# A change to a kernel

A Trainium2 kernel in Tile for eight cores. Each change is traced through the code before it is run; then its result is given, and at the end why.

## The inputs

From the reference program:

~~~python
D_MODEL = 1024
BATCH = 1
SEQ = 1024
DEPTH = 1
N_META = 16
CHUNK = 128
RET_HEADS = 4
RET_DK = 128
RET_DV = 128
DSA_HEADS = 8
DSA_DH = 64
IDX_HEADS = 8
IDX_DH = 64
TOPK_MAX = 256
D_FF = 4 * D_MODEL
N_BUCKETS = 32
MAX_DISTANCE = 128
ROPE_BASE = 10000.0
EPS = 1e-6
NEG = -1e30
RET_W = RET_HEADS * RET_DV
DSA_W = DSA_HEADS * DSA_DH
D_MIX = RET_W + DSA_W
COL_SIZES = (RET_HEADS * RET_DK, RET_HEADS * RET_DK, RET_W, RET_W,
             DSA_W, DSA_DH, DSA_DH, IDX_HEADS * IDX_DH, IDX_DH, IDX_HEADS)
D_IN = sum(COL_SIZES)
SPLIT_POINTS = tuple(int(v) for v in np.cumsum(COL_SIZES)[:-1])
kernel_name = "hymba_retention_dsa_hybrid"
_drawn_inputs = setup_float32
def setup_float32(seed: int = 0) -> dict:
    key = jax.random.key(0)
    ks = jax.random.split(key, 12)
    f32 = jnp.float32
    nrm = lambda k, s: jax.random.normal(k, s, dtype=f32)
    return {
        "x": nrm(ks[0], (BATCH, SEQ, D_MODEL)),
        "meta_tokens": nrm(ks[1], (N_META, D_MODEL)),
        "norm1_w": 1.0 + 0.02 * nrm(ks[2], (DEPTH, D_MODEL)),
        "w_in": nrm(ks[3], (DEPTH, D_MODEL, D_IN)) * D_MODEL ** -0.5,
        "ret_norm_w": 1.0 + 0.02 * nrm(ks[4], (DEPTH, RET_W)),
        "q_norm_w": 1.0 + 0.02 * nrm(ks[5], (DEPTH, DSA_DH)),
        "k_norm_w": 1.0 + 0.02 * nrm(ks[6], (DEPTH, DSA_DH)),
        "rel_bias": 0.5 * nrm(ks[7], (N_BUCKETS, DSA_HEADS)),
        "w_out": nrm(ks[8], (DEPTH, D_MIX, D_MODEL)) * D_MIX ** -0.5,
        "norm2_w": 1.0 + 0.02 * nrm(ks[9], (DEPTH, D_MODEL)),
        "w_ff1": nrm(ks[10], (DEPTH, D_MODEL, D_FF)) * D_MODEL ** -0.5,
        "w_ff2": nrm(ks[11], (DEPTH, D_FF, D_MODEL)) * D_FF ** -0.5,
    }
def setup_float32(seed=0):
    import zlib
    import numpy as np
    out = dict(_drawn_inputs(seed))
    spreads = {}
    factors = {'norm1_w': 2.797, 'ret_norm_w': 6.895, 'q_norm_w': 8.0, 'k_norm_w': 8.0, 'norm2_w': 3.298}
    for name, (base, spread) in spreads.items():
        noise = np.random.default_rng([zlib.crc32(name.encode()), seed]).standard_normal(out[name].shape)
        drawn = base * np.exp(spread * noise) if base else spread * noise
        out[name] = __import__('jax').numpy.asarray(drawn.astype(out[name].dtype))
    for name, factor in factors.items():
        out[name] = (out[name] * factor).astype(out[name].dtype)
    return out
def setup_inputs():
    return {k: jnp.asarray(v).astype(jnp.bfloat16) for k, v in setup_float32(0).items()}
~~~

## The kernel

This version passes the check below. Parts that the changes do not touch are left out, as marked.

~~~python
import math
import numpy as np
import ml_dtypes
from contextlib import ExitStack
from statistics import NormalDist
from concourse import mybir
import concourse.bass as bass
from concourse.libnrt import PhysicalAddress, get_dma_mask_from_physical, logical_to_physical_core_id
F32 = mybir.dt.float32
BF = mybir.dt.bfloat16
HF = mybir.dt.float16
ALU = mybir.AluOpType
ACT = mybir.ActivationFunctionType
AX = mybir.AxisListType
GROUPS = [list(range(8))]
NW = 11
NOUT = 2
NWARM = 8
EPS = 1e-6
NEG = -1e30
D1 = 0.2
DELTAS = (8.0, 3.5)
NB = 1168
bf = ml_dtypes.bfloat16
def input_shard_spec():
    return {"x": (None, ("core_a", "core_b", "hbm"), None)}
def _bucket(d):
    if d < 16:
        return max(d, 0)
    v = 16 + int(np.float32(np.log(np.float32(d) / np.float32(16)) / np.float32(math.log(8.0)) * np.float32(16)))
    return min(v, 31)
def _consts():
# ... lines 33 to 37 left out
    E = np.zeros((128, 128), f)
# ... lines 39 to 89 left out
def kernel(tc, ins, outs):
# ... lines 91 to 94 left out
    V, S_, G, T, SY = nc.vector, nc.scalar, nc.gpsimd, nc.tensor, nc.sync
    C = {k: nc.inline_tensor(v, "c_" + k) for k, v in _consts().items()}
    pid = nc.partition_id()
    SYNC = mybir.DependencyInfo(mybir.DependencyClass.Sync, mybir.DependencyReason.DATA)
    ET = mybir.EngineType
    def after(inst, *deps):
        for d in deps:
            tc.add_manual_dep(inst.ins, d.ins.name, SYNC)
        return inst
    with ExitStack() as es:
# ... lines 105 to 107 left out
        tp = es.enter_context(tc.sbuf_pool(name="tp", bufs=2))
        front = ExitStack()
        pa = es.enter_context(tc.psum_pool(name="pa", bufs=4))
        PS = {"pool": front.enter_context(tc.psum_pool(name="pf", bufs=4))}
        dp = es.enter_context(tc.tile_pool(name="dp", bufs=1, space=bass.MemoryType.DRAM))
        es.enter_context(tc.manual_schedule(engines={ET.PE, ET.Activation, ET.DVE, ET.Pool, ET.SP}))
        def big(shape=(128, 1024), dt=F32):
            return PS["pool"].tile(list(shape), dt, name="big", tag="big", bufs=2)
        def b1(shape, dt=F32):
            return pa.tile(shape, dt, name="b1", tag="b1", bufs=4)
        def f1(shape, dt=F32):
            return PS["pool"].tile(shape, dt, name="f1", tag="f1", bufs=4)
        def sb(name, shape, dt=BF):
            return cp.tile(shape, dt, name=name)
        def wtile(dt=BF):
            return wp.tile([128, 8, 512], dt, name="wt", tag="wt")
        def scr(dt=BF):
            return sp.tile([128, 16, 512], dt, name="scr", tag="scr", bufs=1)
        def f4(name):
            return sp.tile([128, 1040], F32, name=name, tag="f4", bufs=3)
        def b2(name, dt=BF):
            return sp.tile([128, NB], dt, name=name, tag="b2", bufs=4)
        def win(c0, n):
            return w_in[0, :, c0:c0 + n].rearrange("(k p) c -> p k c", p=128)
        S_.preload_act_table_set("natural_log_exp_and_others")
        xt = sb("xt", [128, 1024])
        SY.dma_start(out=xt[:], in_=x[0, :, :])
        ident = sb("ident", [128, 128])
        S_.dma_start(out=ident[:], in_=C["ci"][:, :])
        ident = ident[:]
# ... lines 138 to 172 left out
        def rstd_from(ss, n, p=128, m=1, name="r", bias=None, scale=-0.5):
            lnv = tp.tile([128, 8], F32, name="lnv", tag="lnv")
            o = tp.tile([128, 8], F32, name="rs" + name, tag="rs" + name, bufs=1)
            S_.activation(out=lnv[0:p, 0:m], in_=ss, func=ACT.Ln, bias=eps[0:p, 0:1] if bias is None else bias, scale=1.0 / n)
            S_.activation(out=o[0:p, 0:m], in_=lnv[0:p, 0:m], func=ACT.Exp, scale=scale)
            return o[0:p, 0:m]
        def bc4(ap, p=128):
            return ap.unsqueeze(2).broadcast_to([p, 4, 128])
        front_open = True
        def keep_warm(n):
            wps = f1([128, 512]) if front_open else b1([128, 512])
            for _ in range(n):
                T.matmul(wps[:], lhsT=warm[:, 0:128], rhs=warm[:], start=True, stop=True)
# ... lines 186 to 189 left out
        S_.activation(out=junk[:, 0:512], in_=xt[:, 0:512], func=ACT.Square, accum_out=ss[:, 0:1])
        V.tensor_tensor_reduce(out=junk2[:, 0:512], in0=xt[:, 512:1024], in1=xt[:, 512:1024], scale=1.0, scalar=0.0, op0=ALU.mult, op1=ALU.add, accum_out=ss[:, 1:2])
        V.tensor_scalar(out=ss[:, 2:3], in0=ss[:, 1:2], scalar1=1.0 / 1024, scalar2=EPS, op0=ALU.mult, op1=ALU.add)
        rx = rstd_from(ss[:, 0:1], 1024, name="x", bias=ss[:, 2:3])
        D = sb("D", [128, 128], HF)
        S_.activation(out=D[:], in_=ident, func=ACT.Copy, scale=rx)
# ... lines 196 to 198 left out
        V.tensor_copy(out=n1w[:], in_=vps[:])
        idh = sb("idh", [128, 128], HF)
        V.tensor_copy(out=idh[:], in_=ident)
# ... lines 202 to 208 left out
        V.tensor_tensor(out=uTb[:], in0=tps[1][:], in1=bc4(n1w[:, 4:8]), op=ALU.mult)
# ... lines 210 to 214 left out
        V.tensor_tensor_reduce(out=junk2[0:16, 0:1024], in0=mt, in1=mt, scale=1.0, scalar=0.0, op0=ALU.mult, op1=ALU.add, accum_out=ss[0:16, 3:4])
# ... lines 216 to 218 left out
        evk = sb("evk", [128, 8, 192], HF)
# ... lines 220 to 222 left out
        for i, k in enumerate((4, 5, 6, 7, 0, 1, 2, 3)):
            T.matmul(gI[:], lhsT=wik(k), rhs=uk(k), start=i == 0, stop=i == 7)
        pay_i = S_.copy(out=payi[:], in_=gI[:])
        with tc.collective(replica_groups=GROUPS, shared_outs=[evi[:]], sems=1) as cc:
            (recv,) = cc.sems
# ... lines 228 to 230 left out
        Dm = sb("Dm", [16, 16], HF)
        i_Dm = S_.activation(out=Dm[:], in_=ident[0:16, 0:16], func=ACT.Copy, scale=rm)
        gX = b1([128, 512])
        gA, gMt, smp = gX[:, 0:136], gX[:, 136:280], gX[:, 280:424]
        for k in range(8):
            T.matmul(gA[:, 128:136], lhsT=uk(k), rhs=wC[:, k, 64:72], start=k == 0, stop=k == 7)
        V.tensor_copy(out=iwt[:], in_=gA[:, 128:136])
        diag = sb("diag", [128, 8, 128], HF)
        for h in range(8):
            i_diag = V.tensor_scalar(out=diag[:, h, :], in0=ident, scalar1=iwt[:, h:h + 1], scalar2=None, op0=ALU.mult)
        iqp = f1([128, 4, 128])
        def iq_proj(j):
            for k in range(8):
                w = wB[:, k, j * 128:(j + 1) * 128]
                T.matmul(iqp[:, j, :], lhsT=w, rhs=uk(k), start=k == 0, stop=k == 7)
        wnb = sb("wnb", [128, 1024])
        for hf in range(2):
            ps = f1([128, 512])
            T.matmul(ps[:], lhsT=ones[:], rhs=n2row[:, hf * 512:(hf + 1) * 512], start=True, stop=True)
            S_.copy(out=wnb[:, hf * 512:(hf + 1) * 512], in_=ps[:])
        tpm = f1([128, 8, 16])
        for j in range(4):
            iq_proj(j)
        for k in range(8):
            T.matmul(tpm[:, k, :], lhsT=mt[:, k * 128:(k + 1) * 128], rhs=Dm[:], start=True, stop=True)
        V.tensor_tensor(out=uTm[:], in0=tpm[:], in1=n1w[:].unsqueeze(2).broadcast_to([128, 8, 16]), op=ALU.mult)
        iqT = sb("iqT", [128, 4, 128], HF)
        S_.activation(out=iqT[:], in_=iqp[:], func=ACT.Copy, scale=0.125)
        for k in range(8):
            T.matmul(gA[:, 0:128], lhsT=uk(k), rhs=wKV[:, k, :], start=k == 0, stop=k == 7)
# ... lines 261 to 263 left out
        for k in range(8):
            T.matmul(gMt[:, 128:144], lhsT=wik(k), rhs=uTm[:, k, :], start=k == 0, stop=k == 7)
        S_.activation(out=junk[:, 0:64], in_=gA[:, 0:64], func=ACT.Square, accum_out=kss[:, 0:1])
        S_.activation(out=junk[0:16, 0:64], in_=gM[:, 0:64], func=ACT.Square, accum_out=kss[0:16, 1:2])
        for a in range(2):
            V.tensor_copy(out=ikm[a * 64:a * 64 + 64, a, :], in_=gMt[a * 64:a * 64 + 64, 128:144])
        vp2 = b1([128, 14], BF)
        T.transpose(vp2[:], rows[:], ident[0:14, 0:14])
        wl = []
        for nm, c0 in (("dq", 2048), ("rk", 512)):
            wq[nm] = wtile()
            i = SY.dma_start(out=wq[nm][:], in_=win(c0, 512))
            if nm == "dq":
                after(i, i_Dm)
# ... lines 278 to 291 left out
            if nm == "rk":
                rot = sb("rot", [128, 256])
                SY.dma_start(out=rot[:], in_=C["rot"][bass.ds(pid * 128 + 16, 128), :])
            wl.append(i)
        def wload(src):
            t = wtile()
            i = SY.dma_start(out=t[:], in_=src.rearrange("(k p) c -> p k c", p=128))
            after(i, wl[-NOUT])
            wl.append(i)
            return t
        sm = smp[:, 0:128].rearrange("p (h m) -> p h m", h=8)
        scm = smp[:, 128:144]
        relum = sb("relum", [128, 8, 16], HF)
        rls = sp.tile([128, 16, 512], HF, name="rls", tag="scr", bufs=1)
# ... lines 306 to 312 left out
        def score(j, c):
            for h in (2 * j, 2 * j + 1):
                T.matmul(sc[c][:], lhsT=diag[:, h, :], rhs=relu[h][:, c * 512:(c + 1) * 512], start=h == 0, stop=h == 7)
        s = [[f1([128, 512]), f1([128, 512])] for _ in range(2)]
        for j in range(4):
            for c in range(2):
                for a in range(2):
                    T.matmul(s[c][a][:], lhsT=iqT[64 * a:64 * a + 64, j, :], rhs=evi[64 * a:64 * a + 64, 4 * c:4 * c + 4, :], start=True, stop=True)
                for a in range(2):
                    o, i_ = relu[2 * j + a][:, c * 512:(c + 1) * 512], s[c][a][:]
                    if a == 0 or (j == 1 and c == 1):
                        S_.activation(out=o, in_=i_, func=ACT.Relu)
                    else:
                        V.tensor_scalar(out=o, in0=i_, scalar1=0.0, scalar2=None, op0=ALU.max)
                if j:
                    score(j - 1, c)
                if (j, c) == (0, 0):
                    for jj in range(4):
                        T.matmul(sm[:, 2 * jj:2 * jj + 2, :], lhsT=iqT[:, jj, :], rhs=ikm[:], start=True, stop=True)
                    rk_ = rstd_from(kss[:], 64, m=2, name="k")
                    V.tensor_copy(out=vec[:], in_=vp2[:])
                    V.tensor_scalar(out=vec[:, 12:13], in0=vp2[:, 12:13], scalar1=0.125, scalar2=None, op0=ALU.mult)
                if (j, c) == (0, 1):
                    S_.copy(out=payk[:, 128:192], in_=gA[:, 64:128])
                    V.tensor_scalar(out=relum[:], in0=sm, scalar1=0.0, scalar2=None, op0=ALU.max)
                    V.tensor_scalar(out=kn2[:], in0=gA[:, 0:64].unsqueeze(1).broadcast_to([128, 2, 64]), scalar1=rk_[:, 0:1], scalar2=None, op0=ALU.mult)
                if (j, c) == (1, 0):
                    V.tensor_scalar(out=knm2[:], in0=gM[:, 0:64].unsqueeze(1).broadcast_to([16, 2, 64]), scalar1=rk_[0:16, 1:2], scalar2=None, op0=ALU.mult)
                    V.tensor_copy(out=vm[:], in_=gM[:, 64:128])
                if (j, c) == (1, 1):
# ... lines 343 to 346 left out
                if (j, c) == (2, 0):
                    V.tensor_scalar(out=knT[:], in0=kps[:, 128:144], scalar1=kg, scalar2=None, op0=ALU.mult)
        with tc.collective(replica_groups=GROUPS, shared_outs=[evk[:]], sems=1) as cc:
            (recv,) = cc.sems
            inc = cc.remote_dma_broadcast_einops(evk[:], payk[:], remote_sem=recv, repeat="R p f -> S p R f")
            cc.wait_inc(recv, inc, acquire=[evk[:]])
        def load_w(nm, c0, *deps):
            wq[nm] = wtile()
            i = after(SY.dma_start(out=wq[nm][:], in_=win(c0, 512)), *deps)
            wl.append(i)
        load_w("rv", 1024, pay_k)
        load_w("rq", 0)
# ... lines 359 to 364 left out
        kvbig = sp.tile([128, 15, 576], BF, name="kvall", tag="scr", bufs=1)
# ... lines 366 to 372 left out
        dqn = sb("dqn", [128, 8, 64], HF)
        def proj(nm):
            ps = b1([128, 512]) if nm == "rg" else f1([128, 512])
            for k in range(8):
                T.matmul(ps[:], lhsT=uk(k), rhs=wq[nm][:, k, :], start=k == 0, stop=k == 7)
            return ps[:]
        bias_d = dp.tile([8, NB], BF, name="bias_d")
        brow = b2("brow")[0:8, :]
        bps = []
        for c0 in range(0, NB, 512):
            n = min(512, NB - c0)
            ps = f1([8, 512])
            T.matmul(ps[:, 0:n], lhsT=rb[:], rhs=oh[:, c0:c0 + n], start=True, stop=True)
            S_.copy(out=brow[:, c0:c0 + n], in_=ps[:, 0:n])
        SY.dma_start(out=bias_d[:], in_=brow)
        load_w("rg", 1536)
        tbias = sb("tbias", [128, 8, 256])
        ap0 = bias_d[:, 784:784 + 256]
        SY.dma_start(out=tbias[:], in_=bass.AP(tensor=ap0.tensor, offset=ap0.offset, ap=[[1, 128], [NB, 8], [1, 256]]))
        dqp = proj("dq")
        p_k = proj("rk")
        p_v = proj("rv")
        pm = b1([16, 192])
        pm_k, pm_v = pm[:, 0:128], pm[:, 128:192]
# ... lines 397 to 404 left out
        V.bn_aggr(out=mv[:], in_=st6[:])
        sig = sb("sig", [128, 4], F32)
        S_.activation(out=sig[:, 0:1], in_=mv[:, 1:2], func=ACT.Ln, bias=eps[:, 1:2])
        S_.activation(out=sig[:, 1:2], in_=sig[:, 0:1], func=ACT.Exp, scale=0.5)
        S_.activation(out=dsq[:].rearrange("p h d -> p (h d)"), in_=dqp, func=ACT.Square)
        S_.copy(out=dqs[:].rearrange("p h d -> p (h d)"), in_=dqp)
        w = 32
        while w:
            o = dsq[:, :, 0:w] if w > 1 else qss[:].unsqueeze(2)
            G.tensor_tensor(out=o, in0=dsq[:, :, 0:w], in1=dsq[:, :, w:2 * w], op=ALU.add)
            w //= 2
        St = f4("St")
        for c in range(2):
            V.tensor_tensor(out=St[:, 16 + c * 512:16 + (c + 1) * 512], in0=sc[c][:], in1=zt[:, c * 512:(c + 1) * 512], op=ALU.add)
        V.tensor_copy(out=St[:, 0:16], in_=scm)
        nr = len(DELTAS) + 1
        TT = sb("TT", [128, nr, 2], F32)
        CC = sb("CC", [128, nr, 2], F32)
        mid = sb("mid", [128, 1], F32)
        sg = sig[:, 1:2]
        V.scalar_tensor_tensor(out=TT[:, 0, :], in0=zq[:, 0:2], scalar=sg, in1=mv[:, 0:1].broadcast_to([128, 2]), op0=ALU.mult, op1=ALU.add)
        lo0 = sb("lo0", [128, 1], F32)
        mnm = sb("mnm", [128, 1], F32)
        V.tensor_reduce(out=mnm[:], in_=scm, axis=AX.X, op=ALU.min)
        V.tensor_scalar(out=lo0[:], in0=sg, scalar1=-33.0, scalar2=mv[:, 0:1], op0=ALU.mult, op1=ALU.add)
        cj = b2("cj")[:, 0:1040]
        cj2 = b2("cj2")[:, 0:1040]
# ... lines 432 to 435 left out
        def kv_send(kvmp):
            def go():
                S_.copy(out=kvt[:, 512:576], in_=kvmp[:])
                (recv,) = kvcc.sems
                inc = kvcc.remote_dma_broadcast_einops(kvall, kvt[:], remote_sem=recv, repeat="R p f -> S p R f")
                kvcc.wait_inc(recv, inc, acquire=[kvall])
                kvcm.__exit__(None, None, None)
            return go
        def rotary(name, ps, p, c2, s2, pre=None, src=None):
            if src is None:
                src = tp.tile([128, 4, 128], BF, name="rsrc", tag="rsrc")
                S_.copy(out=src[0:p], in_=ps)
            if pre:
                pre()
            o = sb("rot_" + name, [p, 4, 128])
            t2 = tp.tile([128, 4, 128], BF, name="rt2", tag="rt2")
            G.tensor_tensor(out=o[:], in0=src[0:p], in1=c2, op=ALU.mult)
            G.tensor_tensor(out=t2[0:p, :, 0:64], in0=src[0:p, :, 64:128], in1=s2[:, :, 0:64], op=ALU.mult)
            G.tensor_tensor(out=t2[0:p, :, 64:128], in0=src[0:p, :, 0:64], in1=s2[:, :, 64:128], op=ALU.mult)
            G.tensor_tensor(out=o[:], in0=o[:], in1=t2[0:p], op=ALU.add)
            return o
        def hv(ps):
            return ps.rearrange("p (h d) -> p h d", h=4)
        R = {}
        vr = sb("vr", [128, 512])
        vrm = sb("vrm", [16, 64])
        gb = sb("gb", [128, 512])
        kvt = sb("kvt", [128, 576])
        kvs = sb("kvs", [128, 512])
        ge = sb("ge", [128, 512], F32)
        silu = sb("silu", [128, 512])
        kqT = sb("kqT", [128, 8, 128])
        yT = sb("yT", [128, 8, 128])
        rs = sb("rsT", [128, 4, 128])
        yr = sb("yr", [128, 512])
        def gate(i):
            if i == 0:
                S_.activation(out=ge[:], in_=ge[:], func=ACT.Exp, scale=-1.0, bias=eps[:, 2:3])
            if i == 1:
                S_.activation(out=ge[:], in_=ge[:], func=ACT.Ln, bias=1.0)
            if i == 2:
                S_.activation(out=silu[:], in_=ge[:], func=ACT.Exp, scale=-1.0)
                G.tensor_tensor(out=silu[:], in0=gb[:], in1=silu[:], op=ALU.mult)
        def slot_0():
            src = tp.tile([128, 4, 128], BF, name="rsrc", tag="rsrc")
            S_.copy(out=src[:], in_=hv(p_k))
            R["rq"] = rstd_from(qss[:], 64, m=8, name="q")
            G.tensor_tensor(out=dqn[:], in0=dqs[:], in1=R["rq"].unsqueeze(2).broadcast_to([128, 8, 64]), op=ALU.mult)
            R["k"] = rotary("k", None, 128, rot[:, 0:128].unsqueeze(1).broadcast_to([128, 4, 128]),
                            rot[:, 128:256].unsqueeze(1).broadcast_to([128, 4, 128]), src=src)
        kmr = sb("kmr", [16, 128])
        km, kmt = sb("km", [16, 128]), sb("kmt", [16, 128])
        def slot_1():
            for h in range(4):
                S_.activation(out=vr[:, h * 128:(h + 1) * 128], in_=p_v[:, h * 128:(h + 1) * 128], func=ACT.Copy, scale=zq[:, 8 + h:9 + h])
            S_.copy(out=kmr[:], in_=pm_k)
            S_.copy(out=vrm[:], in_=pm_v)
        def slot_2():
            S_.activation(out=Sp[:], in_=St[:], func=ACT.Identity, bias=nlo[:])
            G.tensor_tensor(out=km[:], in0=kmr[:], in1=rotm[:, 0], op=ALU.mult)
            for a in range(2):
                G.tensor_tensor(out=kmt[:, 64 * a:64 * a + 64], in0=kmr[:, 64 - 64 * a:128 - 64 * a], in1=rotm[:, 1, 64 * a:64 * a + 64], op=ALU.mult)
            G.tensor_tensor(out=km[:], in0=km[:], in1=kmt[:], op=ALU.add)
            R["p_q"] = proj("rq")
            qps = b1([128, 4, 128], HF)
            for j in range(4):
                T.transpose(qps[:, j, :], dqn[:, 2 * j:2 * j + 2, :].rearrange("p a d -> p (a d)"), idh[:])
            for a in range(2):
                rs_ = slice(64 * a, 64 * a + 64)
                S_.activation(out=qT[rs_, a:8:2, :], in_=qps[rs_], func=ACT.Copy, scale=qg[rs_])
            slot_m()
            p_g = proj("rg")
            src = tp.tile([128, 4, 128], BF, name="rsrc", tag="rsrc")
            S_.copy(out=src[:], in_=hv(R["p_q"]))
            kvp, kvmp = b1([128, 4, 128]), b1([128, 64])
            for h in range(4):
                T.matmul(kvp[:, h, :], lhsT=R["k"][:, h, :], rhs=vr[:, h * 128:(h + 1) * 128], start=True, stop=True)
            T.matmul(kvmp[:], lhsT=km[:], rhs=vrm[:], start=True, stop=True)
            S_.copy(out=kvt[:, 0:512], in_=kvp[:].rearrange("p h d -> p (h d)"))
            kv_send(kvmp)()
            R["ge"] = S_.activation(out=ge[:], in_=p_g, func=ACT.Relu, bias=eps[:, 2:3])
            S_.copy(out=gb[:], in_=p_g)
            gate(0)
            gate(1)
            R["q"] = rotary("q", None, 128, rot[:, 0:128].unsqueeze(1).broadcast_to([128, 4, 128]),
                            rot[:, 128:256].unsqueeze(1).broadcast_to([128, 4, 128]), src=src)
            G.tensor_tensor(out=vblk[:], in0=vd[:].unsqueeze(1).broadcast_to([128, 8, 64]), in1=bmask.unsqueeze(2).broadcast_to([128, 8, 64]), op=ALU.mult)
        vd = sb("vd", [128, 64])
        vblk = sb("vblk", [128, 8, 64])
        def ret1():
            ktp = b1([128, 8, 128], BF)
            for h in range(4):
                T.transpose(ktp[:, h, :], R["k"][:, h, :], ident)
            for h in range(4):
                T.transpose(ktp[:, 4 + h, :], R["q"][:, h, :], ident)
            V.tensor_copy(out=kqT[:], in_=ktp[:])
        def ret2():
            rsp = b1([128, 4, 128])
            for h in range(4):
                T.matmul(rsp[:, h, :], lhsT=kqT[:, h, :], rhs=kqT[:, 4 + h, :], start=True, stop=True)
            V.tensor_tensor(out=rs[:], in0=rsp[:], in1=tri.unsqueeze(1).broadcast_to([128, 4, 128]), op=ALU.mult)
        acc = [sb("acc", [128, 512], F32), ge]
        accb = sb("accb", [128, 512])
        def prev(j):
            return kvbig[:, bass.ds(pid + 6 - j, 1), 0:512].rearrange("p a c -> p (a c)")
        def state_pool():
            for j in range(4):
                i1 = kvall[:, :, 512:576] if j == 0 else acc[(j - 1) % 2][:].rearrange("p (a d) -> p a d", a=8)
                o = (acc[j % 2] if j < 3 else accb)[:].rearrange("p (a d) -> p a d", a=8)
                G.tensor_tensor(out=o, in0=prev(j).rearrange("p (a d) -> p a d", a=8), in1=i1, op=ALU.add)
        def retS():
            sps = b1([128, 512])
            for j in range(4, 7):
                T.matmul(sps[:], lhsT=ident, rhs=prev(j), start=j == 4, stop=False)
            T.matmul(sps[:], lhsT=ident, rhs=accb[:], start=False, stop=True)
            S_.copy(out=kvs[:], in_=sps[:])
        def ret3():
            rop = b1([128, 4, 128])
            for h in range(4):
                hs = slice(h * 128, (h + 1) * 128)
                T.matmul(rop[:, h, :], lhsT=rs[:, h, :], rhs=vr[:, hs], start=True, stop=False)
                T.matmul(rop[:, h, :], lhsT=kqT[:, 4 + h, :], rhs=kvs[:, hs], start=False, stop=True)
            rss = sb("rss", [128, 4], F32)
            for h in range(4):
                S_.activation(out=junk[:, 0:128], in_=rop[:, h, :], func=ACT.Square, scale=zq[:, 4 + h:5 + h], accum_out=rss[:, h:h + 1])
            R["rop"], R["rr"] = rop, rstd_from(rss[:], 128, m=4, name="ret")
        def ret3b():
            rr = R["rr"]
            V.tensor_tensor(out=rr, in0=rr, in1=zq[:, 4:8], op=ALU.mult)
            for h in range(4):
                hs = slice(h * 128, (h + 1) * 128)
                V.scalar_tensor_tensor(out=yr[:, hs], in0=R["rop"][:, h, :], scalar=rr[:, h:h + 1], in1=silu[:, hs], op0=ALU.mult, op1=ALU.mult)
        def ret4():
            ytp = b1([128, 4, 128], BF)
            for h in range(4):
                T.transpose(ytp[:, h, :], yr[:, h * 128:(h + 1) * 128], ident)
            V.tensor_tensor(out=yT[:, 0:4, :], in0=ytp[:], in1=bc4(rgw), op=ALU.mult)
        def slot_m():
            mvp = b1([128, 192])
            mbp = mvp[:, 0:128].rearrange("p (m h) -> p m h", m=16)
            for m in range(16):
                T.matmul(mbp[:, m, :], lhsT=ohm[:, m:m + 128], rhs=rb[:], start=True, stop=True)
            T.matmul(mvp[:, 128:192], lhsT=Em, rhs=vm[:], start=True, stop=True)
            S_.copy(out=mbias[:].rearrange("p h m -> p m h"), in_=mbp)
            S_.copy(out=vd[:], in_=mvp[:, 128:192])
        mbias = sb("mbias", [128, 8, 16])
        slots = {0: slot_0, 1: slot_1, 2: slot_2}
        for k in range(nr):
            V.tensor_scalar(out=cj, in0=St[:], scalar1=TT[:, k, 0:1], scalar2=0.0, op0=ALU.is_ge, op1=ALU.add, accum_out=CC[:, k, 0:1])
            S_.activation(out=cj2, in_=St[:], func=ACT.Sign, bias=TT[:, k, 1:2], scale=-1.0, accum_out=CC[:, k, 1:2])
            if k == 0:
                V.tensor_tensor(out=lo0[:], in0=lo0[:], in1=mnm[:], op=ALU.min)
                V.tensor_scalar(out=mid[:], in0=zq[:, 2:3], scalar1=sg, scalar2=mv[:, 0:1], op0=ALU.mult, op1=ALU.add)
                V.tensor_scalar(out=slope[:, 3:4], in0=sg, scalar1=2.0 * D1, scalar2=None, op0=ALU.mult)
                nlo = sb("nlo", [128, 1], F32)
                V.tensor_scalar(out=nlo[:], in0=lo0[:], scalar1=-1.0, scalar2=None, op0=ALU.mult)
            slots[k]()
            if k == nr - 1:
                break
            V.scalar_tensor_tensor(out=cs[:], in0=CC[:, k, 1:2], scalar=-0.5, in1=CC[:, k, 0:1], op0=ALU.mult, op1=ALU.add)
            if k == 0:
                V.scalar_tensor_tensor(out=slope[:, 0:1], in0=CC[:, k, 0:1], scalar=2.0, in1=cs[:], op0=ALU.mult, op1=ALU.subtract)
                V.scalar_tensor_tensor(out=base[:], in0=cs[:].broadcast_to([128, 2]), scalar=0.5, in1=pf[:, 18:20], op0=ALU.mult, op1=ALU.add)
                V.tensor_scalar(out=slope[:, 0:1], in0=slope[:, 0:1], scalar1=-520.0, scalar2=1.0, op0=ALU.add, op1=ALU.max)
                V.reciprocal(out=slope[:, 1:2], in_=slope[:, 0:1])
                V.tensor_tensor(out=slope[:, 0:1], in0=slope[:, 1:2], in1=slope[:, 3:4], op=ALU.mult)
                V.tensor_scalar(out=TT[:, 1, :], in0=base[:], scalar1=slope[:, 0:1], scalar2=mid[:], op0=ALU.mult, op1=ALU.add)
            else:
                V.scalar_tensor_tensor(out=base[:], in0=cs[:].broadcast_to([128, 2]), scalar=0.5, in1=pf[:, 18 + 2 * k:20 + 2 * k], op0=ALU.mult, op1=ALU.add)
                V.tensor_scalar(out=TT[:, k + 1, :], in0=base[:], scalar1=slope[:, 0:1], scalar2=TT[:, k, 0:1], op0=ALU.mult, op1=ALU.add)
        V.tensor_scalar(out=CC[:, :, 1], in0=CC[:, :, 1], scalar1=-0.5, scalar2=520.0, op0=ALU.mult, op1=ALU.add)
        tk = sb("tk", [128, 3, nr, 2], F32)
        V.tensor_scalar(out=tk[:, 0], in0=CC[:], scalar1=256.0, scalar2=1e30, op0=ALU.is_ge, op1=ALU.mult)
        V.tensor_scalar(out=tk[:, 1], in0=CC[:], scalar1=256.0, scalar2=NEG, op0=ALU.is_lt, op1=ALU.mult)
        V.tensor_tensor(out=tk[:, 0], in0=tk[:, 0], in1=TT[:], op=ALU.add)
        V.scalar_tensor_tensor(out=tk[:, 2], in0=CC[:], scalar=256.0, in1=CC[:], op0=ALU.is_lt, op1=ALU.mult)
        V.tensor_tensor(out=tk[:, 1], in0=tk[:, 1], in1=TT[:], op=ALU.add)
        hlc = sb("hlc", [128, 4], F32)
        V.tensor_reduce(out=hlc[:, 0:1], in_=tk[:, 0], axis=AX.XY, op=ALU.min)
        V.tensor_reduce(out=hlc[:, 1:2], in_=tk[:, 1], axis=AX.XY, op=ALU.max)
        V.tensor_reduce(out=hlc[:, 2:3], in_=tk[:, 2], axis=AX.XY, op=ALU.max)
        Y = f4("Y")
        V.scalar_tensor_tensor(out=Y[:], in0=St[:], scalar=hlc[:, 0:1], in1=Sp[:], op0=ALU.is_lt, op1=ALU.mult)
        V.tensor_scalar(out=hlc[:, 2:3], in0=hlc[:, 2:3], scalar1=-1.0, scalar2=255.0, op0=ALU.mult, op1=ALU.add)
        V.tensor_scalar(out=hlc[:, 1:2], in0=hlc[:, 1:2], scalar1=lo0[:], scalar2=0.0, op0=ALU.subtract, op1=ALU.max)
        m8 = sb("m8", [128, 8], F32)
        V.max(out=m8[:], in_=Y[:])
        oh8 = sb("oh8", [128, 8], F32)
        V.scalar_tensor_tensor(out=oh8[:], in0=pf[:, 24:32], scalar=hlc[:, 2:3], in1=m8[:], op0=ALU.is_equal, op1=ALU.mult, accum_out=hlc[:, 3:4])
        thr = sb("thr", [128, 1], F32)
        V.tensor_tensor(out=thr[:], in0=hlc[:, 1:2], in1=hlc[:, 3:4], op=ALU.max)
        M = sb("M", [128, 1040])
        V.tensor_scalar(out=M[:], in0=Sp[:], scalar1=thr[:], scalar2=NEG, op0=ALU.is_lt, op1=ALU.mult)
        front.close()
        PS["pool"] = es.enter_context(tc.psum_pool(name="pb", bufs=2))
        wo = [wload(w_out[0, :, hf * 512:(hf + 1) * 512]) for hf in range(2)]
        w1 = [wload(w_ff1[0, :, j * 512:(j + 1) * 512]) for j in range(8)]
        after(wl[7], R["ge"])
        w2 = {(hf, q): wload(w_ff2[0, q * 1024:(q + 1) * 1024, hf * 512:(hf + 1) * 512]) for hf in range(2) for q in range(4)}
        front_open = False
        Lm = b1([128, 8, 16])
        T.matmul(Lm[:], lhsT=anti, rhs=mbias[:], start=True, stop=False)
        for h in range(8):
            T.matmul(Lm[:, h, :], lhsT=qT[:, h, :], rhs=knT[:], start=False, stop=h == 7)
        Ms = sb("Ms", [128, 8, 16], F32)
        V.tensor_tensor(out=Ms[:], in0=Lm[:], in1=M[:, 0:16].unsqueeze(1).broadcast_to([128, 8, 16]), op=ALU.add)
        nmxm = sb("nmxm", [128, 8], F32)
        V.tensor_reduce(out=nmxm[:], in_=Ms[:], axis=AX.X, op=ALU.max, negate=True)
        nmx = sb("nmx", [128, 8], F32)
        sums = sb("sums", [128, 8], F32)
        def logits(h):
            L = big()
            for c in range(2):
                T.matmul(L[:, c * 512:(c + 1) * 512], lhsT=qT[:, h, :], rhs=evk[:, 4 * c:4 * c + 4, 0:128], start=True, stop=False)
            T.matmul(L[:, bass.ds(pid * 128, 128)], lhsT=anti, rhs=tbias[:, h, 128:256], start=False, stop=False)
            T.matmul(L[:, bass.ds(((pid + 7) % 8) * 128, 128)], lhsT=anti, rhs=tbias[:, h, 0:128], start=False, stop=False)
            for c in range(2):
                T.matmul(L[:, c * 512:c * 512 + 8], lhsT=ident, rhs=warm[:, 0:8], start=False, stop=True)
            Ls = f4("Ls")
            V.tensor_tensor_reduce(out=Ls[:, 0:1024], in0=L[:], in1=M[:, 16:1040], scale=-1.0, scalar=nmxm[:, h:h + 1], op0=ALU.add, op1=ALU.min, accum_out=nmx[:, h:h + 1])
            return Ls
        def expo(h, Ls):
            P = b2("P")
            S_.activation(out=P[:, 0:1024], in_=Ls[:, 0:1024], func=ACT.Exp, bias=nmx[:, h:h + 1], scale=-1.0, accum_out=sums[:, h:h + 1])
            return P
        def pv(h, P):
            n = 4 if h == 7 else 8
            PT = []
            for c0 in range(0, 8, n):
                ptp = b1([128, n, 128], BF)
                for c in range(n):
                    T.transpose(ptp[:, c, :], P[:, (c0 + c) * 128:(c0 + c + 1) * 128], ident)
                pt = tp.tile([128, n, 128], BF, name="PT%d" % n, tag="PT%d" % n)
                if (h in (2, 4, 6)) or (h == 7 and c0 == 0):
                    S_.copy(out=pt[:], in_=ptp[:])
                else:
                    V.tensor_copy(out=pt[:], in_=ptp[:])
                PT += [pt[:, c, :] for c in range(n)]
            return PT
        def pv2(h, PT):
            for c in range(8):
                T.matmul(ops[:, h, :], lhsT=PT[c], rhs=evk[:, c, 128:192], start=h == 0 and c == 0, stop=h == 7 and c == 7, skip_group_check=True)
        Ps, PTs = {}, {}
        LAG = 2
        for h in range(LAG):
            Ps[h] = expo(h, logits(h))
        keep_warm(4)
        ops = b1([128, 8, 64])
        rets = {0: ret1, 1: ret2, 4: retS, 5: ret3}
        Pm = sb("Pm", [128, 8, 16])
        PmT = sb("PmT", [128, 128])
        sm8 = sb("sm8", [128, 8], F32)
        rec = sb("rec", [128, 8], F32)
        odb = sb("odb", [128, 8, 64])
        def meta_keys(g):
            hs = slice(4 * g, 4 * g + 4)
            V.tensor_tensor(out=Ms[:, hs], in0=Ms[:, hs], in1=nmx[:, hs].unsqueeze(2).broadcast_to([128, 4, 16]), op=ALU.add)
            S_.activation(out=Pm[:, hs], in_=Ms[:, hs], func=ACT.Exp)
        def meta_keys2(g):
            hs = slice(4 * g, 4 * g + 4)
            pmp = b1([128, 128], BF)
            T.transpose(pmp[64 * g:64 * g + 64, :], Pm[:, hs].rearrange("p h m -> p (h m)"), ident)
            V.tensor_copy(out=PmT[64 * g:64 * g + 64, :], in_=pmp[64 * g:64 * g + 64, :])
            V.tensor_reduce(out=sm8[:, hs], in_=Pm[:, hs], axis=AX.X, op=ALU.add)
            T.matmul(ops[:, hs], lhsT=PmT[64 * g:64 * g + 64, :], rhs=vblk[64 * g:64 * g + 64, hs], start=False, stop=False, skip_group_check=True)
        def finish_heads(g):
            hs = slice(4 * g, 4 * g + 4)
            V.tensor_tensor(out=sums[:, hs], in0=sums[:, hs], in1=sm8[:, hs], op=ALU.add)
            V.reciprocal(out=rec[:, hs], in_=sums[:, hs])
            V.tensor_tensor(out=odb[:, hs], in0=ops[:, hs], in1=rec[:, hs].unsqueeze(2).broadcast_to([128, 4, 64]), op=ALU.mult)
        def finish_heads2(g):
            dtp = b1([128, 2, 128], BF)
            for j in range(2):
                T.transpose(dtp[:, j, :], odb[:, 4 * g + 2 * j:4 * g + 2 * j + 2, :].rearrange("p a d -> p (a d)"), ident)
            V.tensor_copy(out=yT[:, 4 + 2 * g:6 + 2 * g, :], in_=dtp[:])
        gate(2)
        state_pool()
        for h in range(7):
            if h + LAG < 8:
                Ls = logits(h + LAG)
            PTs[h] = pv(h, Ps[h])
            if h + LAG < 8:
                Ps[h + LAG] = expo(h + LAG, Ls)
            if h >= 1:
                pv2(h - 1, PTs[h - 1])
            if h in rets:
                rets[h]()
            if h == 2:
                meta_keys(0)
            if h == 5:
                meta_keys2(0)
            if h == 6:
                finish_heads(0)
                ret3b()
                meta_keys(1)
        hp = [big()[:, 0:512], big()[:, 0:512]]
        def wo_part(hf, k0, k1):
            for k in range(k0, k1):
                T.matmul(hp[hf], lhsT=yT[:, k, :], rhs=wo[hf][:, k, :], start=False, stop=k == 7)
        for hf in range(2):
            T.matmul(hp[hf], lhsT=ident, rhs=xt[:, hf * 512:(hf + 1) * 512], start=True, stop=False)
        finish_heads2(0)
        pv2(6, PTs[6])
        ret4()
        PTs[7] = pv(7, Ps[7])
        wo_part(0, 0, 4)
        meta_keys2(1)
        pv2(7, PTs[7])
        wo_part(1, 0, 4)
        wo_part(0, 4, 6)
        wo_part(1, 4, 6)
        finish_heads(1)
        finish_heads2(1)
        h2 = f4("h2")
        hb = b2("hb")
        for hf in range(2):
            wo_part(hf, 6, 8)
            V.tensor_tensor(out=hb[:, hf * 512:(hf + 1) * 512], in0=hp[hf], in1=wnb[:, hf * 512:(hf + 1) * 512], op=ALU.mult)
        u2T = [sb("u2Ta", [128, 4, 128]), sb("u2Tb", [128, 4, 128])]
        u2p = [b1([128, 4, 128], BF) for _ in range(2)]
        for hf in range(2):
            for k in range(4):
                T.transpose(u2p[hf][:, k, :], hb[:, (4 * hf + k) * 128:(4 * hf + k + 1) * 128], ident)
        S_.copy(out=u2T[0][:], in_=u2p[0][:])
        V.tensor_copy(out=u2T[1][:], in_=u2p[1][:])
        for hf in range(2):
            V.tensor_copy(out=h2[:, hf * 512:(hf + 1) * 512], in_=hp[hf])
        ss2 = sb("ss2", [128, 1], F32)
        junk3 = b2("junk3")
        h1t = scr()
        h1 = h1t[:, 0:8, :].rearrange("p k (a c) -> p (k a) c", a=4)
        for j in range(8):
            fp = b1([128, 4, 128])
            for m in range(4):
                for k in range(8):
                    T.matmul(fp[:, m, :], lhsT=w1[j][:, k, m * 128:(m + 1) * 128], rhs=u2T[k // 4][:, k % 4, :], start=k == 0, stop=k == 7)
            rl = tp.tile([128, 4, 128], BF, name="rl", tag="rl")
            S_.activation(out=rl[:], in_=fp[:], func=ACT.Relu)
            V.tensor_tensor(out=h1[:, 4 * j:4 * j + 4, :], in0=rl[:], in1=rl[:], op=ALU.mult)
            if j == 0:
                S_.activation(out=junk3[:, 0:1024], in_=h2[:, 0:1024], func=ACT.Square, accum_out=ss2[:])
                r2 = rstd_from(ss2[:], 1024, name="h2", scale=-1.0)
        ob = sb("ob", [128, 1024])
        pieces = ((0, 256), (256, 256), (512, 256), (768, 256))
        oalls = [wtile() for _ in pieces]
        oall = [o[:, :, 0:n] for o, (c0, n) in zip(oalls, pieces)]
        def piece(i):
            c0, n = pieces[i]
            op_ = b1([128, n])
            for a0, a1 in ((c0, min(c0 + n, 512)), (max(c0, 512), c0 + n)):
                if a0 >= a1:
                    continue
                hf = a0 // 512
                for k in range(32):
                    T.matmul(op_[:, a0 - c0:a1 - c0], lhsT=h1[:, k, :], rhs=w2[hf, k // 8][:, k % 8, a0 - hf * 512:a1 - hf * 512], start=k == 0, stop=k == 31)
            V.scalar_tensor_tensor(out=ob[:, c0:c0 + n], in0=op_[:], scalar=r2, in1=h2[:, c0:c0 + n], op0=ALU.mult, op1=ALU.add)
        for i in range(len(pieces)):
            piece(i)
        with tc.collective(replica_groups=GROUPS, shared_outs=oall, sems=4) as cc:
            for arm in tc.SwitchCoreId([mybir.EngineType.Pool, mybir.EngineType.SP]):
# ... lines 796 to 798 left out
                home = PhysicalAddress.from_phys(phys[0], node_id=arm.node_id_4)
                for i, (c0, n) in enumerate(pieces):
                    cc.remote_dma(oall[i][:, rank, :], ob[:, c0:c0 + n], remote_sem=cc.sems[i], pid=home.pnc,
                                  routing_id=home.rid, dma_engine_mask=get_dma_mask_from_physical(phys[rank], phys[0]))
                    if rank == 0:
                        cc.wait_inc(cc.sems[i], sum(bin(get_dma_mask_from_physical(p, phys[0])).count("1") for p in phys), acquire=[oall[i]])
                        SY.dma_start(out=out[0, :, c0:c0 + n].rearrange("(r p) f -> p r f", p=128), in_=oall[i])
~~~

## The check

Each version is built for the chip and then run in the instruction-level simulator with its race detector on. The run must end, and the outputs must be finite and agree with the reference within bounds. A version can fail by a data race, a semaphore race, a deadlock, NaN or inf, wrong values, a read of memory that it has not written, or a refusal by the build. The simulator fills memory that was never written with NaN and refuses most reads of bytes that still belong to an earlier tile. Tile gives a tile its slot at its first write; tiles of one tag take their slots in the order in which the code first writes them, while other ready work may be reordered; a deadlock over slots is found when the kernel is built.

## Change 1, to the kernel above

~~~diff
--- before.py
+++ after.py
@@ -503,16 +503,16 @@
             for a in range(2):
                 rs_ = slice(64 * a, 64 * a + 64)
                 S_.activation(out=qT[rs_, a:8:2, :], in_=qps[rs_], func=ACT.Copy, scale=qg[rs_])
-            slot_m()
-            p_g = proj("rg")
-            src = tp.tile([128, 4, 128], BF, name="rsrc", tag="rsrc")
-            S_.copy(out=src[:], in_=hv(R["p_q"]))
             kvp, kvmp = b1([128, 4, 128]), b1([128, 64])
             for h in range(4):
                 T.matmul(kvp[:, h, :], lhsT=R["k"][:, h, :], rhs=vr[:, h * 128:(h + 1) * 128], start=True, stop=True)
+            S_.copy(out=kvt[:, 0:512], in_=kvp[:].rearrange("p h d -> p (h d)"))
+            src = tp.tile([128, 4, 128], BF, name="rsrc", tag="rsrc")
+            S_.copy(out=src[:], in_=hv(R["p_q"]))
             T.matmul(kvmp[:], lhsT=km[:], rhs=vrm[:], start=True, stop=True)
-            S_.copy(out=kvt[:, 0:512], in_=kvp[:].rearrange("p h d -> p (h d)"))
             kv_send(kvmp)()
+            slot_m()
+            p_g = proj("rg")
             R["ge"] = S_.activation(out=ge[:], in_=p_g, func=ACT.Relu, bias=eps[:, 2:3])
             S_.copy(out=gb[:], in_=p_g)
             gate(0)
@@ -666,7 +666,7 @@
                 for c in range(n):
                     T.transpose(ptp[:, c, :], P[:, (c0 + c) * 128:(c0 + c + 1) * 128], ident)
                 pt = tp.tile([128, n, 128], BF, name="PT%d" % n, tag="PT%d" % n)
-                if (h in (2, 4, 6)) or (h == 7 and c0 == 0):
+                if (h in (2, 6)) or (h == 7 and c0 == 0):
                     S_.copy(out=pt[:], in_=ptp[:])
                 else:
                     V.tensor_copy(out=pt[:], in_=ptp[:])
@@ -674,7 +674,7 @@
             return PT
         def pv2(h, PT):
             for c in range(8):
-                T.matmul(ops[:, h, :], lhsT=PT[c], rhs=evk[:, c, 128:192], start=h == 0 and c == 0, stop=h == 7 and c == 7, skip_group_check=True)
+                T.matmul(ops[:, h, :], lhsT=PT[c], rhs=evk[:, c, 128:192], start=h == 0 and c == 0, stop=False, skip_group_check=True)
         Ps, PTs = {}, {}
         LAG = 2
         for h in range(LAG):
@@ -691,60 +691,77 @@
             hs = slice(4 * g, 4 * g + 4)
             V.tensor_tensor(out=Ms[:, hs], in0=Ms[:, hs], in1=nmx[:, hs].unsqueeze(2).broadcast_to([128, 4, 16]), op=ALU.add)
             S_.activation(out=Pm[:, hs], in_=Ms[:, hs], func=ACT.Exp)
-        def meta_keys2(g):
+        def finish_sums(g):
+            hs = slice(4 * g, 4 * g + 4)
+            V.tensor_reduce(out=sm8[:, hs], in_=Pm[:, hs], axis=AX.X, op=ALU.add)
+            V.tensor_tensor(out=sums[:, hs], in0=sums[:, hs], in1=sm8[:, hs], op=ALU.add)
+            V.reciprocal(out=rec[:, hs], in_=sums[:, hs])
+        def finish_heads(g):
+            hs = slice(4 * g, 4 * g + 4)
+            V.tensor_tensor(out=odb[:, hs], in0=ops[:, hs], in1=rec[:, hs].unsqueeze(2).broadcast_to([128, 4, 64]), op=ALU.mult)
+        def meta_t(g):
             hs = slice(4 * g, 4 * g + 4)
             pmp = b1([128, 128], BF)
             T.transpose(pmp[64 * g:64 * g + 64, :], Pm[:, hs].rearrange("p h m -> p (h m)"), ident)
             V.tensor_copy(out=PmT[64 * g:64 * g + 64, :], in_=pmp[64 * g:64 * g + 64, :])
-            V.tensor_reduce(out=sm8[:, hs], in_=Pm[:, hs], axis=AX.X, op=ALU.add)
-            T.matmul(ops[:, hs], lhsT=PmT[64 * g:64 * g + 64, :], rhs=vblk[64 * g:64 * g + 64, hs], start=False, stop=False, skip_group_check=True)
-        def finish_heads(g):
+        def meta_mm(g):
             hs = slice(4 * g, 4 * g + 4)
-            V.tensor_tensor(out=sums[:, hs], in0=sums[:, hs], in1=sm8[:, hs], op=ALU.add)
-            V.reciprocal(out=rec[:, hs], in_=sums[:, hs])
-            V.tensor_tensor(out=odb[:, hs], in0=ops[:, hs], in1=rec[:, hs].unsqueeze(2).broadcast_to([128, 4, 64]), op=ALU.mult)
+            T.matmul(ops[:, hs], lhsT=PmT[64 * g:64 * g + 64, :], rhs=vblk[64 * g:64 * g + 64, hs], start=False, stop=g == 1, skip_group_check=True)
         def finish_heads2(g):
             dtp = b1([128, 2, 128], BF)
             for j in range(2):
                 T.transpose(dtp[:, j, :], odb[:, 4 * g + 2 * j:4 * g + 2 * j + 2, :].rearrange("p a d -> p (a d)"), ident)
             V.tensor_copy(out=yT[:, 4 + 2 * g:6 + 2 * g, :], in_=dtp[:])
+        state_pool()
         gate(2)
-        state_pool()
-        for h in range(7):
+        hp = []
+        def wo_part(hf, k0, k1):
+            for k in range(k0, k1):
+                T.matmul(hp[hf], lhsT=yT[:, k, :], rhs=wo[hf][:, k, :], start=False, stop=k == 7)
+        def wo_x(hf):
+            hp.append(big()[:, 0:512])
+            T.matmul(hp[hf], lhsT=ident, rhs=xt[:, hf * 512:(hf + 1) * 512], start=True, stop=False)
+        for h in range(8):
             if h + LAG < 8:
                 Ls = logits(h + LAG)
+            if h == 6:
+                wo_x(0)
+            if h == 7:
+                wo_x(1)
+                pv2(6, PTs[6])
+                finish_heads2(0)
+                ret4()
             PTs[h] = pv(h, Ps[h])
             if h + LAG < 8:
                 Ps[h + LAG] = expo(h + LAG, Ls)
-            if h >= 1:
+            if 1 <= h < 7:
                 pv2(h - 1, PTs[h - 1])
-            if h in rets:
-                rets[h]()
+            if h == 0:
+                ret1()
+            if h == 1:
+                ret2()
             if h == 2:
                 meta_keys(0)
+            if h == 3:
+                retS()
+            if h == 4:
+                ret3()
+                meta_t(0)
+                finish_sums(0)
             if h == 5:
-                meta_keys2(0)
-            if h == 6:
+                meta_mm(0)
+                meta_keys(1)
                 finish_heads(0)
                 ret3b()
-                meta_keys(1)
-        hp = [big()[:, 0:512], big()[:, 0:512]]
-        def wo_part(hf, k0, k1):
-            for k in range(k0, k1):
-                T.matmul(hp[hf], lhsT=yT[:, k, :], rhs=wo[hf][:, k, :], start=False, stop=k == 7)
-        for hf in range(2):
-            T.matmul(hp[hf], lhsT=ident, rhs=xt[:, hf * 512:(hf + 1) * 512], start=True, stop=False)
-        finish_heads2(0)
-        pv2(6, PTs[6])
-        ret4()
-        PTs[7] = pv(7, Ps[7])
+        meta_t(1)
+        finish_sums(1)
         wo_part(0, 0, 4)
-        meta_keys2(1)
         pv2(7, PTs[7])
+        meta_mm(1)
+        finish_heads(1)
         wo_part(1, 0, 4)
         wo_part(0, 4, 6)
         wo_part(1, 4, 6)
-        finish_heads(1)
         finish_heads2(1)
         h2 = f4("h2")
         hb = b2("hb")
~~~

### Trace

1. Diff, hunk by hunk.
 - `slot_2`: `slot_m()` and `proj("rg")` move behind `kvp`, `kvmp` and `kv_send`. Touches tag `b1` (4 banks), tag `rsrc` (2), `kvt`, and the kv collective.
 - `pv`: head 4's `pt` copy goes from ScalarE to VectorE.
 - `pv2`: `stop=False` throughout; `meta_mm(1)` now carries `stop`.
 - `meta_keys2` and the old `finish_heads` are split into `meta_t`, `meta_mm`, `finish_sums`, `finish_heads` (`PmT`, `sm8`, `sums`, `rec`, `odb`, `ops`).
 - `state_pool()` now precedes `gate(2)` (`ge`, `acc`, `accb`, `silu`).
 - `hp` tiles (tag `big`, 2 slots) are first written at h=6 and h=7; the loop runs to 8; `ret1`..`ret4`, `retS` and the tail are moved.

2. `slot_2`: can the engine orders wait on each other? First-write order in `b1` is now `qps`, `kvp`, `kvmp`, `mvp`, then `p_g`. The fifth tile, `p_g`, needs one slot back: `qps` is read by the two `qT` copies, first in ScalarE's order here. `kvp` is read by `S_.copy(out=kvt[:, 0:512]...`, which precedes the `src` copy. The `kvmp` matmul needs `km`, whose Pool instructions stand at the head of `slot_2`, and `vrm` from `slot_1`. `R["k"]` and `vr` come from slots 0 and 1. Nothing earlier in an order waits for something later.

3. `kv_send`: are both parts of `kvt` written before the send? `kvt[:, 0:512]` is copied earlier, `kvt[:, 512:576]` inside `go`, then `remote_dma_broadcast_einops` follows. `rotary("q")` still comes later on Pool, and its `src` is written by ScalarE before the send. `rsrc` has two slots, the other holding slot 0's `src`, which Pool reads before. `slot_m` writes `vd` and `mbias`, and `vd` is read by `vblk` at the end. The opening of `kvcm` is left out. The move closes on the printed lines.

4. `ops` accumulation: `pv2(0)` is the one `start`, at h=1, and clears bits for the whole bank. The Trainium skill's PSUM page says later matmuls without that flag add where the bit is set and overwrite where it is clear, so each head's first write overwrites and the rest add. `meta_mm(0)` at h=5 follows `pv2(4)`, so heads 0..3 are complete and head 4 untouched by it. `finish_heads(0)` then reads heads 0..3 and gets finished sums. `meta_mm(1)` follows `pv2(7)`. `last_mm` has no observable effect on the chip.

5. Sums: does `finish_sums(0)` at h=4 see everything? `expo(0..3)` were issued by h=1, and `Pm[:, 0:4]` at h=2 after `logits(4)`. For group 1, `meta_keys(1)` at h=5 follows `logits(7)` and `expo(7)` of the same trip. `finish_sums(1)` comes after the loop. `PmT` group 0 is written in h=4 and read in h=5. All in order.

6. `b1` in the loop. h=0: `ptp`, `ktp`. h=1: `ptp`, `ops`, `rsp`. h=4: `ptp`, `rop`, `pmp`, with `ops` held. h=5: `ptp` takes the slot of the evacuated h=4 `ptp` or `pmp`; `rop` is freed by `ret3b`. h=7: `dtp`, `ytp`, `ptp`, `ptp` beside `ops`; the last needs `dtp` back, and VectorE's copy of `dtp` stands before its h=7 `pt` copy. No cycle.

7. `big`: `hp[0]` at h=6 needs the slot of L6, read by VectorE in `logits(6)` at h=4. `hp[1]` needs L7, read at h=5. `wo_part(0, 0, 4)` needs `yT[:, 0:4]` from `ret4` (h=7), and k=4,5 come from `finish_heads2(0)`. `PT8` has two slots: `pv2(5)` at h=6 and `pv2(6)` at h=7 free them. `hp` starts precede every `start=False` into them.

8. `state_pool()` before `gate(2)`: does either touch the other's bytes? `acc = [sb("acc", [128, 512], F32), ge]`, so `acc[1]` is `ge` itself. Run the loop: j=0 writes `acc[0]`; j=1 writes `acc[1 % 2]`, that is `ge[:]`, with `prev(0)+prev(1)` plus the meta part; j=2 reads `ge` and writes `acc[0]`; j=3 writes `accb`. Then `gate(2)` runs `S_.activation(out=silu[:], in_=ge[:], func=ACT.Exp, scale=-1.0)`. In the old order ScalarE read `ge = ln(1 + exp(-g))` first and the Pool write came after. Now it reads the partial retention state.

9. Does anything save the old `ge`? `gate(0)` and `gate(1)` work in place in `ge`; no copy is made, and `gb` holds only the raw gate. Both accesses go through the same tile, so Tile orders ScalarE behind Pool's j=1 write: no race, and `ge` has certainly been written. The sigmoid is lost on every schedule. ScalarE waits for Pool, which waits for a collective whose sends are already issued, so nothing hangs.

10. How large is exp(-state)? The weights of `norm1_w` carry a factor of 2.797, so projections have a spread near 2.8. A k·v product is near 7.8, and a sum of 128 near 88 at unit weight. Rotary uses one table for k and q, so the printed lines show no scale on k there. `tri` has no head index and `prev(j)` are added unweighted, so decay must sit in `zq[:, 8 + h]` on `vr` and `zq[:, 4:8]` on the output. That makes the state globally weighted, probably growing with position. The filling of `zq` is left out.

11. A state entry below about -88.7 takes `Exp` with `scale=-1.0` past fp32 and bf16. With 65,536 entries per core and a spread of 88 or more, such entries are many. Then `silu = gb * inf`, `yr` is infinite, and the `wo` matmuls would spread inf and NaN. Only a small scale inside `zq[:, 8:12]` would keep the values finite, though still wrong by orders of magnitude.

12. Weighing: build, slots, accumulation bits and orders closed in steps 2 to 7. The certain fault is step 8's overwrite of `ge`. The forecast is a failure; overflow to inf or NaN is the likelier form, with finite wrong values the alternative if the unseen scale is small.

Verdict before the run: it produces NaN or inf (chance of passing: 2 in 100).

### Result

The version produced NaN or inf.

~~~text
concourse.bass_interp.WorkerFailure: Worker process crashed during simulation: 3 (exit code 1), 4 (exit code 1), 5 (exit code 1), 6 (exit code 1)
Worker 3 raised bass_rust.NonfiniteError: dt.float32@ge_566_set:[[512, 128], [1, 512]]_acted has 14152 nonfinite elements, 21.59423828125%
(The other workers' errors are in this exception's `raised`, and on stderr.)
~~~

## Trying a fix

Steps 8 and 11 found it: worker 3's `ge_566_set`, suffixed `_acted`, is the `Exp` result over `ge`, with 14152 of 512 x 128 elements nonfinite, 21.59%. Workers 4, 5 and 6 print no details. The read must precede the overwrite; the Pool multiply may stay behind `state_pool()`.

~~~diff
--- before.py
+++ after.py
@@ -476,4 +476,5 @@
             if i == 2:
                 S_.activation(out=silu[:], in_=ge[:], func=ACT.Exp, scale=-1.0)
+            if i == 3:
                 G.tensor_tensor(out=silu[:], in0=gb[:], in1=silu[:], op=ALU.mult)
         def slot_0():
@@ -713,6 +714,7 @@
                 T.transpose(dtp[:, j, :], odb[:, 4 * g + 2 * j:4 * g + 2 * j + 2, :].rearrange("p a d -> p (a d)"), ident)
             V.tensor_copy(out=yT[:, 4 + 2 * g:6 + 2 * g, :], in_=dtp[:])
+        gate(2)
         state_pool()
-        gate(2)
+        gate(3)
         hp = []
         def wo_part(hf, k0, k1):
~~~

The `Exp` again reads the gate's logarithm, and Pool's j=1 write into `ge` waits for that read. Each engine keeps the changed order, no tile is added, and `silu` is complete before `ret3b` at h=5. ScalarE's `Exp` needs nothing from `state_pool`, so no cycle arises. The remaining risk is a second fault in the moved `slot_2` or loop parts that the early stop hid; the slot counts speak against one. Chance of passing: 89 in 100.

The patched version passed the check.

The run confirms that reading `ge` before the state's write removes the fault, and the check reports no second fault in the moved `slot_2` and loop parts; it was not on a chip. The message names no instruction, so "is the `Exp` result" is inferred. The patch cures the fault and keeps `state_pool()` ahead of the Pool multiply. It gives up only the `Exp`'s place behind `state_pool()`: Pool's j=1 write again waits for it. A tile of its own for `acc[1]` would also end the overwrite, if SBUF has room for it; that was not tried.

## Why change 1 failed

The rule that decides the case comes from the code: `acc[1]` and `ge` are one tile, so the order of the calls decides which data a read gets. Tile keeps the two accesses in that order, which rules out a race but not the wrong value. In the kernel before the change, `gate(2)` stood ahead of `state_pool()`, and that alone protected the gate's value.

On a chip (not run) the same instructions would read the same wrong state, so the gate would be lost there too, whatever the checker says.

The trace in hindsight. The trace's forecast was right. Step 8 decided it, and step 9 correctly ruled out a race. In step 1, "`ret1`..`ret4`, `retS` and the tail are moved" is false for two: `ret1` and `ret2` keep trips 0 and 1, as in `rets`; nothing rested on it. Step 2 calls the `qT` copies first in ScalarE's order without naming the `Sp` activation, which stands before them in `slot_2`; it reads only `St` and `nlo`, both written earlier, so the conclusion holds.

Steps 10 and 11 guess at the left-out filling of `zq`. The result settles that doubt: the state is large enough to overflow, and the alternative of finite wrong values falls away. The spread near 88 recounts as 2.797 squared, about 7.8, times the root of 128, about 11.3. The infinite `yr` of step 11 is not what the run reported; the named tensor is `ge`. The patched version's pass bears out steps 2 to 7, which found no fault in slots, accumulation or engine orders.

To carry over. When a call is moved across another, list every tile that either one writes, aliases in Python lists such as `acc` included, and check that each value kept in a reused tile has had its last read before the tile is overwritten.
